# A change to a kernel

A Trainium2 kernel in Tile. Each change is traced through the code before it is run; then its result is given, and at the end why.

## The inputs

From the reference program:

~~~python
D_MODEL = 1024
BATCH = 1
SEQ = 512
DEPTH = 1
N_MEM = 256
N_BRANCH = 4
W_BRANCH = D_MODEL // 2
POOL_WINDOWS = (2, 4, 8, 16)
POOL_GROUP = W_BRANCH // len(POOL_WINDOWS)
DIL_GROUPS = ((128, 1), (512, 4), (2048, 16))
ATT_HEADS = 8
ATT_HEAD_DIM = W_BRANCH // ATT_HEADS
SSM_GROUP = 16
SSM_GROUPS = W_BRANCH // SSM_GROUP
SSM_STATE = 64
SGU_CHUNK = 128
SGU_GROUPS = 4
SGU_GROUP_DIM = W_BRANCH // SGU_GROUPS
X_HEADS = 4
X_HEAD_DIM = 128
D_FF = 4 * D_MODEL
REL_BUCKETS = 32
REL_MAX_DIST = 2048
EPS = 1e-6
NEG_INF = -1e30
N_ATT_COLS = 3 * len(DIL_GROUPS) * W_BRANCH
OFF_POOL = 0
OFF_ATT = OFF_POOL + W_BRANCH
OFF_SSM = OFF_ATT + N_ATT_COLS
OFF_SGU = OFF_SSM + W_BRANCH
OFF_GATE = OFF_SGU + 2 * W_BRANCH
IN_WIDTH = OFF_GATE + N_BRANCH * D_MODEL
kernel_name = 'hybrid_gated_parallel_mixer_block'
~~~

The reference program's inputs, by name, type and shape:

~~~text
x: float32 [1, 512, 1024]
mem: float32 [1, 256, 1024]
rel_bias: float32 [32, 24]
g_mix_pre: float32 [1, 1024]
g_mix_post: float32 [1, 1024]
w_in: float32 [1, 1024, 10752]
gate_b: float32 [1, 4, 1024]
pool_w: float32 [1, 4, 128, 128]
pool_scale: float32 [1, 512]
a_re: float32 [1, 32, 64]
a_im: float32 [1, 32, 64]
log_dt: float32 [1, 32]
b_re: float32 [1, 32, 64, 16]
b_im: float32 [1, 32, 64, 16]
c_re: float32 [1, 32, 16, 64]
c_im: float32 [1, 32, 16, 64]
d_skip: float32 [1, 512]
w_glu: float32 [1, 512, 512]
b_glu: float32 [1, 512]
sgu_ln_g: float32 [1, 512]
sgu_ln_b: float32 [1, 512]
w_s: float32 [1, 4, 128, 128]
b_s: float32 [1, 4, 128]
w_up: float32 [1, 4, 512, 1024]
w_out: float32 [1, 1024, 1024]
g_x_pre: float32 [1, 1024]
g_x_post: float32 [1, 1024]
g_mem: float32 [1, 1024]
w_cq: float32 [1, 1024, 512]
w_ckv: float32 [1, 1024, 1024]
w_co: float32 [1, 512, 1024]
g_ff_pre: float32 [1, 1024]
g_ff_post: float32 [1, 1024]
w_ff1: float32 [1, 1024, 4096]
w_ff2: float32 [1, 4096, 1024]
~~~

## The kernel

This version passes the check below. Parts that the changes do not touch are left out, as marked.

~~~python
from contextlib import ExitStack
import numpy as np
import concourse.bass as bass
import concourse.tile as tile
from concourse import mybir
from concourse._compat import with_exitstack
F32 = mybir.dt.float32
F32R = mybir.dt.float32r
AF = mybir.ActivationFunctionType
ALU = mybir.AluOpType
P = 128
T = 512
D = 1024
EPS = 1e-6
NEG = -1e30
HEADS = 8
NPAIR = 4
NST = 16
NPRE = 5
DILS = (1, 4, 16)
BANDS = (128, 128, 32)
OFF_POOL = 0
OFF_Q = 512
OFF_K = OFF_Q + 1536
OFF_V = OFF_K + 1536
OFF_SSM = 5120
OFF_SGU = OFF_SSM + 512
OFF_GATE = OFF_SGU + 1024
V_GMIX, V_GMEM, V_GATEB, V_POOLS, V_DSK, V_BGLU, V_ARE, V_AIM, V_LDT = 0, 8, 16, 48, 52, 56, 60, 76, 92
NV = 108
R_MIXPOST, R_XPRE, R_XPOST, R_FFPRE, R_FFPOST, R_LN, R_BS = range(7)
C_ID, C_TRI, C_CNT, C_SEL = 0, 128, 256, 320
NC_ = 320 + 512
INV2PI = float(np.float32(1.0 / (2.0 * np.pi)))
MAGIC = float(np.float32(1.5 * 2.0 ** 23))
# ... lines 36 to 38 left out
PI_LIM = float(np.float32(3.1415925))
HALF_PI = float(np.float32(np.pi / 2))
def chunk_order():
    o = [("L", "w_in", OFF_SSM), ("L", "w_in", OFF_SSM + 128), ("L", "w_in", OFF_POOL + 384), ("L", "w_in", OFF_POOL + 256)]
    o += [("L", "w_in", OFF_POOL + 128), ("L", "w_in", OFF_POOL)]
    o += [("R", "w_in", k, OFF_SGU + 512) for k in range(4)]
    o += [("L", "w_in", OFF_SGU + 128 * c) for c in range(4)]
    def gates(b):
        r = []
        for cp in range(4):
            r += [("L", "w_in", OFF_GATE + b * D + 128 * c) for c in (2 * cp, 2 * cp + 1)]
            r += [("U", "w_up", b, cp)]
        return r
    o += gates(0)
    o += [("L", "w_in", OFF_SSM + 256), ("L", "w_in", OFF_SSM + 384)]
    o += gates(3)
    for g in range(3):
        o += [("R", "w_in", k, OFF_V + 512 * g) for k in range(4)]
    for hp in range(NPAIR):
        for g in range(3):
            o += [("L", "w_in", OFF_Q + 512 * g + 128 * hp), ("L", "w_in", OFF_K + 512 * g + 128 * hp)]
    o += [("U", "w_glu", 0, cp) for cp in range(2)]
    o += gates(2)
    o += gates(1)
    early = [("P", "w_ff1", 128 * c) for c in range(NPRE)]
    for h in range(2):
        for k in range(4):
            o += [("R", "w_out", k, 512 * h)]
            if (h, k) in ((0, 1), (0, 2), (0, 3)):
                o += [early.pop(0)]
    o += [("L", "w_ckv", 128 * c) for c in range(4)]
    for k in range(4):
        o += [("R", "w_ckv", k, 512)]
    for c in range(4):
        o += [("L", "w_cq", 128 * c)]
        if c in (1, 3):
            o += [early.pop(0)]
    o += [("R", "w_co", k, 512 * h) for k in range(2) for h in range(2)]
    o += [("L", "w_ff1", 128 * c) for c in range(NPRE, 32)]
    o += [("R", "w_ff2", k, 512 * h) for h in range(2) for k in range(16)]
    return o
def host_chunk(w, d):
    if d[0] in "LP":
        return w[:, d[2]:d[2] + 128].reshape(8, 128, 128).transpose(1, 0, 2)
    if d[0] == "U":
        return w[d[2]][:, d[3] * 256:d[3] * 256 + 256].reshape(4, 128, 2, 128).transpose(1, 2, 0, 3)
    return w[d[2] * 256:d[2] * 256 + 256, d[3]:d[3] + 512].reshape(2, 128, 512).transpose(1, 0, 2)
@with_exitstack
def body(ctx: ExitStack, tc: tile.TileContext, xT, xn, memT, wch, vec, rows, cst, biasT, poolw, wsT, bst, cbd, out):
    nc = tc.nc
    ctx.enter_context(tc.manual_schedule())
    order = chunk_order()
    NGEN = 52
    NBIG = 12
    WB = [NBIG // 2]
    RB = 3
    LA = 3
    PER = 8
    NWARM = 12
    con = ctx.enter_context(tc.tile_pool(name="con", bufs=1))
    wraw = ctx.enter_context(tc.tile_pool(name="wraw", bufs=RB))
    whl = ctx.enter_context(tc.tile_pool(name="whl", bufs=NBIG))
    hp_ = ctx.enter_context(tc.tile_pool(name="hp", bufs=1))
    gen = ctx.enter_context(tc.tile_pool(name="gen", bufs=NGEN))
    sm = ctx.enter_context(tc.tile_pool(name="sm", bufs=24))
    ps = ctx.enter_context(tc.tile_pool(name="ps", bufs=8, space=bass.MemoryType.PSUM))
    act, dve, pool, pe, sp = nc.scalar, nc.vector, nc.gpsimd, nc.tensor, nc.sync
    def G(name, dt=F32, shape=None):
        return gen.tile(shape or [P, 512], dt, name=name, tag="g")
    def S(name, n=16, dt=F32):
        return sm.tile([P, n], dt, name=name, tag="s")
    def bank(name):
        return ps.tile([P, 512], F32, name=name, tag="b")
    def f32(a):
        return a.bitcast(F32)
    def acopy(o, i, scale=1.0):
        act.activation(out=o, in_=i, func=AF.Copy, scale=scale)
    def lo_of(lo, hi, src, scale=1.0):
        if isinstance(scale, float) and scale == 1.0:
            dve.tensor_sub(out=lo, in0=src, in1=f32(hi))
        else:
            dve.scalar_tensor_tensor(out=lo, in0=src, scalar=scale, in1=f32(hi), op0=ALU.mult, op1=ALU.subtract)
    fore, back = [], []
    def tick(ahead=True):
        if ahead:
            pump()
        for q in (fore, back):
            for g in list(q):
                if next(g, "end") == "end":
                    q.remove(g)
    def later(g):
        fore.append(g)
    def now(g):
        if next(g, "end") != "end":
            fore.append(g)
    def finish(g):
        while g in fore or g in back:
            tick()
    def drain():
        while fore:
            tick()
    def split(hi, lo, src, scale=1.0):
        acopy(hi, src, scale)
        yield
        lo_of(lo, hi, src, scale)
        yield
    raws, queue, pre, at = [], [], [], [0, 0, 0, 0]
    def fetch(parts=1):
        raw = wraw.tile([P, 1024], F32, name="wr", tag="wr")
        for i in range(parts):
            c = slice(1024 * i // parts, 1024 * (i + 1) // parts)
            sp.dma_start(out=raw[:, c], in_=wch[at[0]][:, c])
        raws.append(raw)
        at[0] += 1
    def issue(parts=1):
        raw = raws.pop(0)
        if order[at[1]][0] == "P":
            pre.append([])
            for i in range(2):
                c = slice(512 * i, 512 * i + 512)
                hi, lo = G("ph", F32R), G("pl", F32R)
                acopy(hi, raw[:, c])
                dve.tensor_sub(out=lo, in0=raw[:, c], in1=f32(hi))
                pre[-1].append((hi, lo))
            at[1] += 1
            return
        hi = whl.tile([P, 1024], F32R, name="wh", tag="w")
        lo = whl.tile([P, 1024], F32R, name="wl", tag="w")
        for i in range(parts):
            c = slice(1024 * i // parts, 1024 * (i + 1) // parts)
            acopy(hi[:, c], raw[:, c])
            dve.tensor_sub(out=lo[:, c], in0=raw[:, c], in1=f32(hi[:, c]))
        queue.append((hi, lo))
        at[1] += 1
    def pump():
        if at[1] < len(order) and (order[at[1]][0] == "P" or len(queue) < min(LA, WB[0] - at[3])):
            while len(raws) < 1:
                fetch()
            issue()
        while at[0] < min(len(order), at[1] + RB - 1):
            fetch()
    def chunk(*d, keep=0):
        while order[at[2]][0] == "P":
            at[2] += 1
        assert order[at[2]] == d, (order[at[2]], d)
        at[2] += 1
        at[3] = keep
        while not queue:
            pump()
        at[3] = keep + 1
        hi, lo = queue.pop(0)
        v, n = {"L": ("p (k c) -> p k c", {"k": 8}), "U": ("p (c k m) -> p c k m", {"c": 2, "k": 4}),
                "R": ("p (k c) -> p k c", {"k": 2})}[d[0]]
        return hi.rearrange(v, **n), lo.rearrange(v, **n)
    def mm3(o, lh, ll, rh, rl, start, stop):
        pe.matmul(out=o, lhsT=lh, rhs=rh, start=start, stop=False)
        pe.matmul(out=o, lhsT=lh, rhs=rl, start=False, stop=False)
        pe.matmul(out=o, lhsT=ll, rhs=rh, start=False, stop=stop)
    def proj(d, ah, al, n=T):
        wh, wl = chunk(*d)
        b = bank("pj")
        for k in range(8):
            mm3(b[:, :n], wh[:, k], wl[:, k], ah(k), al(k), k == 0, k == 7)
            if k == 3 and n == T:
                tick()
        tick()
        return b
    ct = con.tile([P, NC_], F32, name="ct")
    vt = con.tile([P, NV], F32, name="vt")
    ident = ct[:, C_ID:C_ID + 128]
    ones = con.tile([P, P], F32, name="ones")
    mhalf = con.tile([P, 16], F32, name="mhalf")
    mone = con.tile([P, 16], F32, name="mone")
    econ = con.tile([P, 16], F32, name="econ")
    rs0 = con.tile([P, 4], F32, name="rs0")
    selr = con.tile([16, 512], F32R, name="selr")
    gbh = con.tile([P, 32], F32, name="gbh")
    bgh = con.tile([P, 4], F32, name="bgh")
    hh = hp_.tile([P, 8, T], F32R, name="hh", tag="hh")
    hl = hp_.tile([P, 8, T], F32R, name="hl", tag="hl")
    def kth(t):
        return lambda k: t[:, k]
    def gx(k):
        return vt[:, V_GMIX + k:V_GMIX + k + 1]
    xk = [G("xk") for k in range(8)]
    xh = [G("xh", F32R) for k in range(8)]
    xl = [G("xl", F32R) for k in range(8)]
    PIECES = (slice(0, 256), slice(256, 512), slice(512, 1024))
    pair = [wraw.tile([P, 1024], F32, name="wr", tag="wr") for _ in range(2)]
    sp.dma_start(out=vt, in_=vec)
    for n, c in enumerate(PIECES):
        for j in range(2):
            sp.dma_start(out=pair[j][:, c], in_=wch[j][:, c])
            sp.dma_start(out=xk[2 * n + j], in_=xT[:, 2 * n + j])
    for k in (6, 7):
        sp.dma_start(out=xk[k], in_=xT[:, k])
    at[0] = 2
    fetch()
    sp.dma_start(out=ct, in_=cst)
    dve.memset(ones, 1.0)
    dve.memset(mhalf, -0.5)
    dve.memset(mone, -1.0)
    dve.memset(econ, float(np.float32(np.e)))
    acopy(rs0, ones[:, 0:4])
    wu = bank("wu")
    for _ in range(NWARM):
        pe.matmul(out=wu[:, 0:P], lhsT=ones, rhs=ones, start=True, stop=True)
    def xsplit(k):
        acopy(xh[k], xk[k], gx(k))
        lo_of(xl[k], xh[k], xk[k], gx(k))
    pair_hl = [[whl.tile([P, 1024], F32R, name=n, tag="w") for n in ("wh", "wl")] for _ in range(2)]
    for n, c in enumerate(PIECES):
        for j in range(2):
            hi, lo = pair_hl[j]
            acopy(hi[:, c], pair[j][:, c])
            xsplit(2 * n + j)
            dve.tensor_sub(out=lo[:, c], in0=pair[j][:, c], in1=f32(hi[:, c]))
    for k in (6, 7):
        xsplit(k)
    at[1] = at[2] = 2
    def rstd(o, ss, n, scale):
        v = S("var")
        dve.tensor_scalar(out=v[:, :n], in0=ss, scalar1=scale, scalar2=EPS, op0=ALU.mult, op1=ALU.add)
        pool.tensor_tensor(out=o, in0=v[:, :n], in1=mhalf[:, :n], op=ALU.pow)
    def rstd1(o, ms, e):
        v = S("var")
        pool.tensor_scalar(out=v[:, 0:1], in0=ms, scalar1=e, scalar2=None, op0=ALU.add)
        pool.tensor_tensor(out=o, in0=v[:, 0:1], in1=mhalf[:, 0:1], op=ALU.pow)
    def sums(b, acc, nt):
        for i in range(nt):
            pe.matmul(out=b[:, i:i + 1], lhsT=acc[:, i * P:(i + 1) * P], rhs=ones[:, 0:1], start=True, stop=True)
    def spread(b, nt, rs):
        rstd(rs[:, :nt], b[:, :nt], nt, 1.0 / D)
        dg = G("dg")
        for i in range(nt):
            dve.tensor_scalar(out=dg[:, i * P:(i + 1) * P], in0=ident, scalar1=rs[:, i:i + 1], scalar2=None, op0=ALU.mult)
        return dg
    def spread_mm(r, dg, nt):
        for i in range(nt):
            pe.matmul(out=r[:, i * P:(i + 1) * P], lhsT=ones, rhs=dg[:, i * P:(i + 1) * P], start=True, stop=True)
    mag = con.tile([P, NST], F32, name="mag")
    Mc = con.tile([P, NST, 9], F32, name="Mc")
    Ms = con.tile([P, NST, 9], F32, name="Ms")
    Cp = [G(f"Cp{i}", F32, [P, 8, 2, 32]) for i in range(2)]
    EC = G("EC", F32, [P, NST, 32])
    ES = G("ES", F32, [P, NST, 32])
    def ts(o, a, s1, op0, s2=None, op1=None):
        if s2 is None:
            pool.tensor_scalar(out=o, in0=a, scalar1=s1, scalar2=None, op0=op0)
        else:
            pool.tensor_scalar(out=o, in0=a, scalar1=s1, scalar2=s2, op0=op0, op1=op1)
    def tt(o, a, b, op):
        pool.tensor_tensor(out=o, in0=a, in1=b, op=op)
    MUL, ADD, SUB = ALU.mult, ALU.add, ALU.subtract
    seeded = []
    def ssm_params():
        wk = G("wk", F32, [P, 32, 16])
        ids = iter(range(32))
        def N():
            return wk[:, next(ids)]
        are, aim, ldt = (vt[:, c:c + 16] for c in (V_ARE, V_AIM, V_LDT))
        lre, dt, a, th = N(), N(), N(), N()
# ... lines 301 to 321 left out
        tt(ab, ab, kf, ADD)
        act.activation(out=Ms.rearrange("p j l -> p (j l)"), in_=ang, func=AF.Sin)
        act.activation(out=Mc.rearrange("p j l -> p (j l)"), in_=ab, func=AF.Sin)
        act.activation(out=hs, in_=hs, func=AF.Sin)
        yield
        pool.memset(EC[:, :, 0:1], 1.0)
        pool.memset(ES[:, :, 0:1], 0.0)
        tmp = G("stmp", F32, [P, NST, 32])
        for lv in range(5):
# ... lines 331 to 340 left out
            if lv > 1:
                yield
        seeded.append(True)
        yield
        tt(mag, econ, a, ALU.pow)
# ... lines 346 to 379 left out
        for _ in range(26):
# ... lines 381 to 394 left out
    u_t, ust, gy = {}, {}, {}
    def ssm_u(i, b, r=None, wait=0):
        u = G("u")
        if r is None:
# ... lines 399 to 402 left out
        for _ in range(wait):
# ... lines 404 to 418 left out
    def ssm_tile(j):
        i, q = divmod(j, 4)
        raw = G("braw", F32, [96, 2, 128])
        sp.dma_start(out=raw, in_=bst[:, j])
# ... lines 423 to 426 left out
        bs = G("bs", F32R, [96, 2, 128])
# ... lines 428 to 441 left out
        br, bi = bank("br"), bank("bi")
        U = ust.pop(j)
# ... lines 444 to 447 left out
        dve.tensor_mul(out=a, in0=br, in1=C)
        dve.tensor_mul(out=d_, in0=br, in1=Sn)
        yield
        dve.tensor_mul(out=b_, in0=bi, in1=Sn)
        dve.tensor_mul(out=c_, in0=bi, in1=C)
        yield
        dve.tensor_add(out=a, in0=a, in1=b_)
# ... lines 455 to 475 left out
        yield
        while len(seeded) < 2:
            yield
        y = bank("y")
# ... lines 480 to 489 left out
        g = G(f"gy{i}")
        act.activation(out=g, in_=t, func=AF.Gelu_apprx_tanh)
        gy[i] = g
        yield
    def ssm():
        live, wait = [], 10
        j = 0
        while j < NST or live:
            if j < NST and wait <= 0 and j in ust and seeded:
                live.append(ssm_tile(j))
                j += 1
                wait = PER
            wait -= 1
            for g in list(live):
                if next(g, "end") == "end":
                    live.remove(g)
            yield
    def branch():
        return [G(f"bh{k}", F32R) for k in range(4)], [G(f"bl{k}", F32R) for k in range(4)]
# ... lines 509 to 514 left out
        for _ in range(wait):
            yield
        cur, sh = s0, 1
        while sh < w:
            nx = G("p1")
            dve.tensor_add(out=nx[:, sh:], in0=cur[:, sh:], in1=cur[:, :T - sh])
            acopy(nx[:, :sh], cur[:, :sh])
            cur, sh = nx, sh * 2
            yield
        p = G("pp")
        dve.scalar_tensor_tensor(out=p, in0=cur, scalar=1.0 / w, in1=s0, op0=MUL, op1=SUB)
        dve.tensor_mul(out=cur[:, :16], in0=cur[:, :16], in1=ct[:, C_CNT + 16 * g:C_CNT + 16 * g + 16])
        yield
        dve.tensor_sub(out=p[:, :16], in0=cur[:, :16], in1=s0[:, :16])
        for _ in range(6):
            yield
        o = bank("po")
        pe.matmul(out=o, lhsT=pw[:, g], rhs=p, start=True, stop=True)
        yield
        yield from split(pa[0][g], pa[1][g], o, vt[:, V_POOLS + g:V_POOLS + g + 1])
    def first_pair():
        bs = [bank(f"f{j}") for j in range(2)]
        for k in range(8):
            for j in range(2):
                hi, lo = (t[:, P * k:P * k + P] for t in pair_hl[j])
                mm3(bs[j], hi, lo, xh[k], xl[k], k == 0, k == 7)
        return bs
    def first(i):
        wh, wl = chunk(*order[i])
        b = bank(f"f{i}")
        for k in range(8):
            mm3(b, wh[:, k], wl[:, k], xh[k], xl[k], k == 0, k == 7)
            if k == 3:
                tick()
        tick()
        return b
    def start():
        acc = [G("acc"), G("acc")]
        for k in range(8):
            sq = acc[k] if k < 2 else G("sq")
            act.activation(out=sq, in_=xk[k], func=AF.Square)
            if k > 1:
                dve.tensor_add(out=acc[k % 2], in0=acc[k % 2], in1=sq)
            if k == 3:
                issue()
        dve.tensor_add(out=acc[0], in0=acc[0], in1=acc[1])
        next(params)
        yield
        yield
        yield
        sb = bank("ssq")
        sums(sb, acc[0], 4)
        dg = spread(sb, 4, rs0)
        back.append(params)
        yield
        yield
        r = bank("rb")
        spread_mm(r, dg, 4)
        R = G("R")
        acopy(R, r)
        yield
        hk = {}
        def h_(k):
            hk[k] = G("hk")
            dve.scalar_tensor_tensor(out=hk[k], in0=xk[k], scalar=gx(k), in1=R, op0=MUL, op1=MUL)
            acopy(hh[:, k], hk[k])
        def l_(k):
            lo_of(hl[:, k], hh[:, k], hk.pop(k))
        now(ssm_u(0, fb[0], R))
        h_(0)
        yield
        now(ssm_u(1, fb[1], R, 14))
        h_(1)
        l_(0)
        back.append(ssm())
        acopy(selr, ct[0:16, C_SEL:C_SEL + 512])
        yield
        for k in range(2, 9):
            if k < 8:
                h_(k)
            l_(k - 1)
            if 2 <= k < 6:
                while fb[k] is None:
                    yield
                pg.append(pool_group(5 - k, fb[k], R, k * 2))
                now(pg[-1])
            yield
    pg = []
    params = ssm_params()
    next(params)
    st_gen = start()
    fb = [None] * 6
    fb[0], fb[1] = first_pair()
    next(st_gen)
    sp.dma_start(out=pw, in_=poolw)
    back.append(st_gen)
    for i in range(2, 6):
        fb[i] = first(i)
    dve.tensor_scalar(out=gbh, in0=vt[:, V_GATEB:V_GATEB + 32], scalar1=0.5, scalar2=None, op0=MUL)
    dve.tensor_scalar(out=bgh, in0=vt[:, V_BGLU:V_BGLU + 4], scalar1=0.5, scalar2=None, op0=MUL)
    def row(r, n=D, off=0):
        t = [G("row") for _ in range(n // 512)]
        for i, x in enumerate(t):
            sp.dma_start(out=x, in_=rows[r, off + 512 * i:off + 512 * i + 512].partition_broadcast(P))
        return t
    ln = row(R_LN)
    bs_row = row(R_BS, 512)[0]
    wsm = G("wsm", F32, [P, 4, 128])
    sp.dma_start(out=wsm, in_=wsT)
    vf = {}
    def seg(a, i):
        return lambda k: a[:, k, P * i:P * i + P]
    def xseg(a, i):
        return lambda k: a[k][:, P * i:P * i + P]
    def stride4(a, r):
        return lambda k: a[:, k].rearrange("p (l r) -> p r l", r=4)[:, r]
    def natural(descs, cols, sink):
        banks, n = [None] * len(cols), len(descs)
        for c, d in enumerate(descs):
            wh, wl = chunk(*d)
            for i, (ah, al) in enumerate(cols):
                if c == 0:
                    banks[i] = bank("nat")
                for kk in range(2):
                    k = 2 * c + kk
                    mm3(banks[i], ah(k), al(k), wh[:, kk], wl[:, kk], k == 0, k == 2 * n - 1)
                if i % 2 == 1:
                    tick()
                if c == n - 1:
                    later(sink(i, banks[i]))
    def sgu_v(i, b):
        v = G(f"vf{i}")
        act.activation(out=v, in_=b, func=AF.Gelu_apprx_tanh, scale=rs0[:, i:i + 1])
        yield
        st, mv, rs = S("st"), S("mv"), S("rs")
# ... lines 650 to 657 left out
        yield
    natural([("R", "w_in", k, OFF_SGU + 512) for k in range(4)], [(xseg(xh, i), xseg(xl, i)) for i in range(4)], sgu_v)
    finish(st_gen)
    tri = ct[:, C_TRI:C_TRI + 128]
    dve.tensor_mul(out=wsm, in0=wsm, in1=tri.unsqueeze(1).to_broadcast([P, 4, 128]))
    da = branch()
    def sgu_u(c, b):
        ug = G("ug")
        act.activation(out=ug, in_=b, func=AF.Gelu_apprx_tanh)
        yield
        while len(vf) < 4:
            yield
        for _ in range(8 + 3 * c):
            yield
        sv = bank("sv")
        for i in range(4):
            pe.matmul(out=sv[:, P * i:P * i + P], lhsT=vf[i][:, P * c:P * c + P], rhs=wsm[:, c], start=True, stop=True)
        yield
        t = G("svt")
        dve.tensor_add(out=t.rearrange("p (n t) -> p n t", n=4), in0=sv.rearrange("p (n t) -> p n t", n=4),
                       in1=bs_row[:, P * c:P * c + P].unsqueeze(1).to_broadcast([P, 4, P]))
        yield
        dve.tensor_mul(out=t, in0=t, in1=ug)
        yield
        yield from split(da[0][c], da[1][c], t)
    for c in range(4):
        later(sgu_u(c, proj(("L", "w_in", OFF_SGU + 128 * c), kth(hh), kth(hl))))
    merged = {}
    def gates(bi, br, last=None):
        bh, bl = br
        for cp in range(4):
            gt = {}
            def gate(c, b):
                gt[c] = G("gt")
                act.activation(out=gt[c], in_=b, func=AF.Tanh, scale=0.5, bias=gbh[:, 8 * bi + c:8 * bi + c + 1])
                yield
            def up(c, b, gt):
                if c not in merged:
                    merged[c] = G(f"mg{c}")
                    dve.scalar_tensor_tensor(out=merged[c], in0=gt[c], scalar=1.0, in1=b, op0=ADD, op1=MUL)
                    yield
                    return
                dve.scalar_tensor_tensor(out=gt[c], in0=gt[c], scalar=1.0, in1=b, op0=ADD, op1=MUL)
                yield
                dve.tensor_add(out=merged[c], in0=merged[c], in1=gt[c])
                yield
                if last:
                    yield from last(c)
            for c in (2 * cp, 2 * cp + 1):
                later(gate(c, proj(("L", "w_in", OFF_GATE + bi * D + 128 * c), kth(hh), kth(hl))))
            wh, wl = chunk("U", "w_up", bi, cp)
            for cc in range(2):
                b = bank("up")
                for k in range(4):
                    mm3(b, wh[:, cc, k], wl[:, cc, k], bh[k], bl[k], k == 0, k == 3)
                tick()
                later(up(2 * cp + cc, b, gt))
    for g in pg:
        finish(g)
    gates(0, pa)
    for i in (2, 3):
        later(ssm_u(i, proj(("L", "w_in", OFF_SSM + 128 * i), kth(hh), kth(hl))))
    gates(3, da)
    WB[0] = NBIG // 2 - 3
    V = {}
    for g in range(3):
        def sink(i, b, g=g):
            if i % 2 == 0:
                t = whl.tile([P, 1024], F32, name=f"V{g}{i}", tag="w")
                V[g, i], V[g, i + 1] = t[:, 0:512], t[:, 512:1024]
            acopy(V[g, i], b)
            yield
        natural([("R", "w_in", k, OFF_V + 512 * g) for k in range(4)],
                [(seg(hh, i), seg(hl, i)) if g == 0 else (stride4(hh, i), stride4(hl, i)) for i in range(4)], sink)
    att, stats, sums_ = {}, [], {}
    def attention(hp, q, k, bias):
        if hp % 2 == 0:
            stats.append((S("stA", 32), S("stB", 32)))
        stA, stB = stats[hp // 2]
        units = [(h, i) for i in range(4) for h in range(2)]
        Lt, Pt, PTb, PTt = {}, {}, {}, {}
        o_ = {}
        def qk(i):
            lo = 0 if i else 128
            s = slice(P * i, P * i + P)
            for h in range(2):
                Lt[2 * i + h] = bank("L")
            for g in range(3):
                for h in range(2):
                    e = slice(64 * h, 64 * h + 64)
                    L = Lt[2 * i + h]
                    if g == 0:
                        ks = slice(P * (i - 1) + lo, P * (i - 1) + lo + 256)
                        for n, (a, b) in enumerate(((0, 0), (0, 1), (1, 0))):
                            pe.matmul(out=L[:, lo:lo + 256], lhsT=q[0][a][e, s], rhs=k[0][b][e, ks], start=n == 0, stop=n == 2)
                    else:
                        pe.matmul(out=L[:, 128 + 128 * g:256 + 128 * g], lhsT=q[g][e, s], rhs=k[g][e, s], start=True, stop=True)
        def parts(u):
            h, i = units[u]
            for st, sl in ((stA, slice(0 if i else 128, 256)), (stB, slice(256, 512))):
                c = 8 * i + 4 * (hp % 2) + h
                yield sl, st[:, c:c + 1], st[:, c + 2:c + 3]
        def mx(u):
            L, Pm = Lt.pop(u), G("Pm")
            Pt[u] = Pm
            for sl, nm, _ in parts(u):
                dve.tensor_tensor_reduce(out=Pm[:, sl], in0=L[:, sl], in1=bias[units[u][0]][:, sl], scale=-1.0, scalar=1e38,
                                         op0=ADD, op1=ALU.min, accum_out=nm)
        def ex(u):
            Pm = Pt[u]
            for sl, nm, s in parts(u):
                act.activation(out=Pm[:, sl], in_=Pm[:, sl], func=AF.Exp, scale=-1.0, bias=nm, accum_out=s)
        def tr(u):
            Pm = Pt.pop(u)
            b = PTb[u] = bank("PT")
            for s in range(0 if units[u][1] else 128, 512, 128):
                pe.transpose(out=b[:, s:s + 128], in_=Pm[:, s:s + 128], identity=ident)
        def ev(u):
            lo = 0 if units[u][1] else 128
            b, o = PTb.pop(u), G("PTs")
            PTt[u] = o
            if u % 2:
                dve.tensor_copy(out=o[:, lo:], in_=b[:, lo:])
            else:
                acopy(o[:, lo:], b[:, lo:])
        def pv(i):
            if i == 0:
# ... lines 785 to 787 left out
            for n, (O, v) in enumerate((("A", (0, i - 1)), ("A", (0, i)), ("B", (1, i)), ("B", (2, i)))):
                if n == 0 and i == 0:
                    continue
                for h in range(2):
# ... lines 792 to 810 left out
    def join(hp, stA, stB):
# ... lines 812 to 824 left out
        A = stA.rearrange("p (n k c) -> p n k c", k=2, c=2)
        B = Bs.rearrange("p (n k c) -> p n k c", k=2, c=2)
# ... lines 827 to 835 left out
        yield
        act.activation(out=e, in_=e, func=AF.Exp)
        tt(z3[:, 0], e4[:, :, 0], A[:, :, 1], MUL)
        tt(z3[:, 1], e4[:, :, 1], B[:, :, 1], MUL)
# ... lines 840 to 856 left out
        yield
        wr = G("wr", F32R, [16, 512])
        acopy(wr, x3[0:16])
        yield
        for n in range(2):
            oAs, oBs = sums_.pop(hp + n)
            rA, rB = bank("rA"), bank("rB")
            pe.matmul(out=rA, lhsT=selr[:, 256 * n:256 * n + 128], rhs=wr, start=True, stop=True)
            pe.matmul(out=rB, lhsT=selr[:, 256 * n + 128:256 * n + 256], rhs=wr, start=True, stop=True)
            yield
            dve.tensor_mul(out=oAs, in0=oAs, in1=rA)
# ... lines 868 to 872 left out
    def qk_in(o, n, b, g, sc):
        if g == 0:
            o[n] = G("qh", F32R), G("ql", F32R)
            yield from split(*o[n], b, sc)
            return
        t = G("qk")
        o[n] = t
        acopy(t.rearrange("c (r p) -> c p r", r=4), b.rearrange("c (p r) -> c p r", r=4), sc)
        yield
    for hp in range(NPAIR):
        q, k = {}, {}
        for g in range(3):
            for o, off, sc in ((q, OFF_Q, 0.125), (k, OFF_K, 1.0)):
                later(qk_in(o, g, proj(("L", "w_in", off + 512 * g + 128 * hp), kth(hh), kth(hl)), g, sc))
        def run(hp=hp, q=q, k=k):
            bias = []
            for h in range(2):
                t = G("bias")
                sp.dma_start(out=t, in_=biasT[2 * hp + h])
                bias.append(t)
            yield
            yield
            yield from attention(hp, q, k, bias)
        back.append(run())
    while len(gy) < 4:
        tick()
    ga = branch()
    for i in range(4):
        later(split(ga[0][i], ga[1][i], gy[i]))
    tick()
    tick()
    ca = branch()
    def glu(c, b):
        t = G("gl")
        act.activation(out=t, in_=b, func=AF.Tanh, scale=0.5, bias=bgh[:, c:c + 1])
        yield
        dve.scalar_tensor_tensor(out=t, in0=t, scalar=1.0, in1=gy[c], op0=ADD, op1=MUL)
        yield
        yield from split(ca[0][c], ca[1][c], t, 0.5)
    for cp in range(2):
        wh, wl = chunk("U", "w_glu", 0, cp)
        for cc in range(2):
            b = bank("glu")
            for k in range(4):
                mm3(b, wh[:, cc, k], wl[:, cc, k], ga[0][k], ga[1][k], k == 0, k == 3)
            tick()
            later(glu(2 * cp + cc, b))
    gates(2, ca)
    while back:
        tick()
    WB[0] = NBIG // 2
    ba = branch()
    for i in range(4):
        later(split(ba[0][i], ba[1][i], att[i]))
    tick()
    tick()
    mh = [G(f"mh{k}", F32R, [P, 2, 256]) for k in range(4)]
    ml = [G(f"ml{k}", F32R, [P, 2, 256]) for k in range(4)]
    def memk(t):
        return lambda k: t[k // 2][:, k % 2]
    def memseg(t, i):
        return lambda k: t[k // 2][:, k % 2, P * i:P * i + P]
    def mem_norm():
        mk = []
        for kp in range(4):
            t = G("mk", F32, [P, 2, 256])
            sp.dma_start(out=t, in_=memT[:, 2 * kp:2 * kp + 2])
            mk.append(t)
        yield
        sqs = []
        for kp in range(4):
            sq = G("msq", F32, [P, 2, 256])
            act.activation(out=sq, in_=mk[kp], func=AF.Square)
            sqs.append(sq)
            if kp % 2:
                yield
# ... lines 949 to 963 left out
        R = G("R")
# ... lines 965 to 975 left out
    mem_gen = mem_norm()
    back.append(mem_gen)
    mgh = [G(f"mgh{c}", F32R) for c in range(8)]
    mgl = [G(f"mgl{c}", F32R) for c in range(8)]
    gates(1, ba, lambda c: split(mgh[c], mgl[c], merged[c], 0.5))
    x_t = {}
    for i in range(4):
        for h in range(2):
            t = G(f"x{i}{h}")
            sp.dma_start(out=t, in_=xn[:, i, 512 * h:512 * h + 512])
            x_t[i, h] = t
    yg, ssd = {}, {}
    RD = float(D) ** -0.5
    def half_ms(s, h, t):
        act.activation(out=G("sqj"), in_=t, func=AF.Square, scale=RD, accum_out=s[:, h:h + 1])
        if h == 0:
            ts(s[:, 2:3], s[:, 0:1], EPS, ADD)
    def half0(i, b, g_post):
        ssd[i] = S("ss")
        yg[i] = G("yg")
        half_ms(ssd[i], 0, b)
        dve.tensor_mul(out=yg[i], in0=b, in1=g_post[0])
        yield
    def norm1(i, b, g_post):
        s, rs = ssd[i], S("rs")
        half_ms(s, 1, b)
        y1 = G("yg1")
        dve.tensor_mul(out=y1, in0=b, in1=g_post[1])
        rstd1(rs[:, 0:1], s[:, 1:2], s[:, 2:3])
        yield
        for h, y in enumerate((yg.pop(i), y1)):
            dve.scalar_tensor_tensor(out=x_t[i, h], in0=y, scalar=rs[:, 0:1], in1=x_t[i, h], op0=MUL, op1=ADD)
    def next_h(i, b, g_post, g_pre, th, tl, slack):
# ... lines 1009 to 1020 left out
        for _ in range(slack):
            yield
        bs = []
        for h in range(2):
            b = bank("ht")
            for k in range(4):
                pe.transpose(out=b[:, P * k:P * k + P], in_=hn[h][:, P * k:P * k + P], identity=ident)
            bs.append(b.rearrange("p (k t) -> p k t", k=4))
        yield
        sl = [(slice(None), slice(4 * h, 4 * h + 4), slice(P * i, P * i + P)) for h in range(2)]
        for h in range(2):
            acopy(th[sl[h]], bs[h])
        for h in range(2):
            dve.tensor_sub(out=tl[sl[h]], in0=bs[h], in1=f32(th[sl[h]]))
        yield
    h2h = hp_.tile([P, 8, T], F32R, name="h2h", tag="hh")
    h2l = hp_.tile([P, 8, T], F32R, name="h2l", tag="hl")
    gpost, gpre = row(R_MIXPOST), row(R_XPRE)
    def lk(t, i):
        return lambda k: t[k][:, P * i:P * i + P]
    natural([("R", "w_out", k, 0) for k in range(4)], [(lk(mgh, i), lk(mgl, i)) for i in range(4)], lambda i, b: half0(i, b, gpost))
    ng, nb = [], [None] * 4
    def out_mm(i, c, w):
        if c == 0:
            nb[i] = bank("nat")
        for kk in range(2):
            k = 2 * c + kk
            mm3(nb[i], lk(mgh, i)(k), lk(mgl, i)(k), w[0][:, kk], w[1][:, kk], k == 0, k == 7)
# ... lines 1049 to 1055 left out
    for i in range(4):
        for c in range(2):
            out_mm(i, 2 + c, held[c])
        tick()
        ng.append(next_h(i, nb[i], gpost, gpre, h2h, h2l, 2))
        now(ng[i])
    kT = [G(f"kT{c}", F32R, [P, 2, 256]) for c in range(4)]
    def kT_in(c, b):
        yield from split(kT[c][:, 0], kT[c][:, 1], b[:, :256])
    finish(mem_gen)
    for c in range(4):
        later(kT_in(c, proj(("L", "w_ckv", 128 * c), memk(mh), memk(ml), 256)))
    vm = {}
    def vm_in(i, b):
        vm[i] = G(f"vh{i}", F32R), G(f"vl{i}", F32R)
        yield from split(*vm[i], b)
# ... lines 1072 to 1074 left out
    def cross(c, s, b):
# ... lines 1076 to 1081 left out
        L = bank("cL")
# ... lines 1083 to 1086 left out
        dve.tensor_reduce(out=st[:, 0:2], in_=L.rearrange("p (i m) -> p i m", i=2), axis=mybir.AxisListType.X, op=ALU.max)
        dve.tensor_scalar(out=st[:, 2:4], in0=st[:, 0:2], scalar1=-xsc, scalar2=None, op0=MUL)
        yield
        Pm = G("cP")
        sl = [slice(256 * ii, 256 * ii + 256) for ii in range(2)]
        for ii in range(2):
            act.activation(out=Pm[:, sl[ii]], in_=L[:, sl[ii]], func=AF.Exp, scale=xsc, bias=st[:, 2 + ii:3 + ii],
                           accum_out=st[:, 4 + ii:5 + ii])
        yield
        dve.reciprocal(out=st[:, 6:8], in_=st[:, 4:6])
        for ii in range(2):
            dve.tensor_scalar(out=Pm[:, sl[ii]], in0=Pm[:, sl[ii]], scalar1=st[:, 6 + ii:7 + ii], scalar2=None, op0=MUL)
        yield
        tb = bank("cT")
        for m in range(2):
            for ii in range(2):
                pe.transpose(out=tb[:, 256 * m + P * ii:256 * m + P * ii + P], in_=Pm[:, 256 * ii + P * m:256 * ii + P * m + P],
                             identity=ident)
        yield
        ph, pl = G("cph", F32R), G("cpl", F32R)
        acopy(ph, tb)
        lo_of(pl, ph, tb)
        yield
        o = bank("co")
        for m in range(2):
            vh, vl = (t[:, P * c:P * c + P] for t in vm[m])
            ms = slice(256 * m, 256 * m + 256)
            mm3(o[:, 0:256], vh, vl, ph[:, ms], pl[:, ms], m == 0, m == 1)
        yield
        hs = slice(256 * s, 256 * s + 256)
        acopy(och[c][:, hs], o[:, 0:256])
        lo_of(ocl[c][:, hs], och[c][:, hs], o[:, 0:256])
        yield
    cg = {}
    for cp in range(2):
        held = [chunk("L", "w_cq", 256 * cp + 128 * c, keep=c) for c in range(2)]
        for s in range(2):
            finish(ng[2 * s])
            finish(ng[2 * s + 1])
            for cc in range(2):
                c = 2 * cp + cc
                wh, wl = held[cc]
                b = bank("pj")
                hs = slice(256 * s, 256 * s + 256)
                for k in range(8):
                    mm3(b[:, 0:256], wh[:, k], wl[:, k], h2h[:, k, hs], h2l[:, k, hs], k == 0, k == 7)
                tick()
                cg[c, s] = cross(c, s, b)
                later(cg[c, s])
    h3h = hp_.tile([P, 8, T], F32R, name="h3h", tag="hh")
    h3l = hp_.tile([P, 8, T], F32R, name="h3l", tag="hl")
# ... lines 1138 to 1140 left out
    for s in range(2):
        bb = {}
        for kp in range(2):
# ... lines 1144 to 1147 left out
            for i in (2 * s, 2 * s + 1):
                for h in range(2):
                    if kp == 0:
                        bb[i, h] = bank("nat")
                    wh, wl = held[2 * kp + h]
                    for kk in range(2):
                        k = 2 * kp + kk
                        mm3(bb[i, h], lk(och, i)(k), lk(ocl, i)(k), wh[:, kk], wl[:, kk], k == 0, k == 3)
                    tick(h == 1)
                if kp:
                    now(half0(i, bb[i, 0], gpost))
                    ng.append(next_h(i, bb[i, 1], gpost, gpre, h3h, h3l, 3))
                    now(ng[i])
    NF = 4
    f, fsp = {}, {}
    def ff_in(c, b):
        r, t = G("fr"), G(f"f{c}")
        act.activation(out=r, in_=b, func=AF.Relu)
        yield
        dve.tensor_mul(out=t, in0=r, in1=b)
        yield
        if c < NF:
            fsp[c] = G(f"fh{c}", F32R), G(f"fl{c}", F32R)
            yield from split(*fsp[c], t)
        else:
            f[c] = t
    hb = [bank("pj") for c in range(NPRE)]
    for s in (slice(0, 256), slice(256, 512)):
        for i in range(s.start // P, s.stop // P):
            finish(ng[i])
        for c in range(NPRE):
            for k in range(8):
                wh, wl = (w[:, P * (k % 4):P * (k % 4) + P] for w in pre[c][k // 4])
                mm3(hb[c][:, s], wh, wl, h3h[:, k, s], h3l[:, k, s], k == 0, k == 7)
                if k % 4 == 3:
                    tick(k == 7)
            if s.start:
                later(ff_in(c, hb[c]))
    for c in range(NPRE, 32):
        later(ff_in(c, proj(("L", "w_ff1", 128 * c), kth(h3h), kth(h3l))))
    gpost = row(R_FFPOST)
    fh = hp_.tile([P, 8, T], F32R, name="fh", tag="hh")
    fl = hp_.tile([P, 8, T], F32R, name="fl", tag="hl")
    drain()
    done_ = [0]
    def ring(upto):
        while done_[0] < min(64, 2 * upto):
            k = done_[0]
            if k % 32 >= NF:
                acopy(fh[:, k % 8], f[k % 32])
                lo_of(fl[:, k % 8], fh[:, k % 8], f[k % 32])
            done_[0] += 1
    def fk(n, k, i):
        t = fsp[k][n] if k < NF else (fh, fl)[n][:, k % 8]
        return t[:, P * i:P * i + P]
# ... lines 1203 to 1225 left out
        for _ in norm1(i, banks[i], gpost):
# ... lines 1227 to 1229 left out
def _buckets(n):
    exact = 16
    nf = np.maximum(n, 1).astype(np.float32)
    large = exact + (np.log(nf / exact) / np.log(2048 / exact) * (32 - exact)).astype(np.int32)
    large = np.minimum(large, 31)
    return np.where(n < exact, n, large).astype(np.int32)
# ... lines 1236 to 1242 left out
    wch = np.empty((len(order), P, 1024), f32)
    for i, d in enumerate(order):
        wch[i] = host_chunk(w[d[1]], d).reshape(P, 1024)
    def cols(v):
        return v.reshape(-1, P).T
# ... lines 1248 to 1266 left out
    bias = np.empty((HEADS, P, 512), f32)
# ... lines 1268 to 1293 left out
def kernel(**inputs):
# ... lines 1295 to 1299 left out
    for k, v in arrays.items():
        feed["in_" + k] = v
        args[k] = nc.dram_tensor("in_" + k, v.shape, F32, kind="ExternalInput").ap()
    out = nc.dram_tensor("out_0_dram", (T, D), F32, kind="ExternalOutput").ap()
# ... lines 1304 to 1308 left out
~~~

## The check

Each version is built for the chip and then run in the instruction-level simulator with its race detector on. The run must end, and the outputs must be finite and agree with the reference within bounds. A version can fail by a data race, a semaphore race, a deadlock, NaN or inf, wrong values, a read of memory that it has not written, or a refusal by the build. The simulator fills memory that was never written with NaN and refuses most reads of bytes that still belong to an earlier tile. Tile gives a tile its slot at its first write; tiles of one tag take their slots in the order in which the code first writes them, while other ready work may be reordered; a deadlock over slots is found when the kernel is built. The race detector takes semaphore waits and drains, with what follows from them, as order. Queue order serves between TensorE's matmuls and transposes, except in the row-tile case below; on another engine it does not order a compute instruction's write after an earlier compute instruction's read, whatever the distance. It also counts as data races, when nothing orders them, two engines on one PSUM bank and 32-partition quadrant, reads included; two matmuls from different row tiles of one tiling mode into one bank and quadrant; and two Pool instructions in which different Q7 cores both read or both write the same 16 partitions, the cores being counted from each operand's start partition. A wait on an engine's compute instruction covers its earlier compute instructions. Most reads of SBUF or PSUM bytes last written under another tensor's name are refused, padding included.

## Change 1, to the kernel above

~~~diff
--- before.py
+++ after.py
@@ -57,8 +57,8 @@
     for hp in range(NPAIR):
         for g in range(3):
             o += [("L", "w_in", OFF_Q + 512 * g + 128 * hp), ("L", "w_in", OFF_K + 512 * g + 128 * hp)]
-    o += [("U", "w_glu", 0, cp) for cp in range(2)]
-    o += gates(2)
+    ahead = gates(2)
+    o += ahead[:2] + [("U", "w_glu", 0, cp) for cp in range(2)] + ahead[3:5] + [ahead[2]] + ahead[5:]
     o += gates(1)
     early = [("P", "w_ff1", 128 * c) for c in range(NPRE)]
     for h in range(2):
@@ -71,7 +71,7 @@
         o += [("R", "w_ckv", k, 512)]
     for c in range(4):
         o += [("L", "w_cq", 128 * c)]
-        if c in (1, 3):
+        if c in (1, 2):
             o += [early.pop(0)]
     o += [("R", "w_co", k, 512 * h) for k in range(2) for h in range(2)]
     o += [("L", "w_ff1", 128 * c) for c in range(NPRE, 32)]
@@ -224,16 +224,19 @@
     xh = [G("xh", F32R) for k in range(8)]
     xl = [G("xl", F32R) for k in range(8)]
     PIECES = (slice(0, 256), slice(256, 512), slice(512, 1024))
-    pair = [wraw.tile([P, 1024], F32, name="wr", tag="wr") for _ in range(2)]
+    four = [[t[:, c] for c in PIECES] for t in (wraw.tile([P, 1024], F32, name="wr", tag="wr") for _ in range(3))]
+    g0, g1 = G("wr0"), G("wr1")
+    four.append([g0[:, 0:256], g0[:, 256:512], g1])
     sp.dma_start(out=vt, in_=vec)
     for n, c in enumerate(PIECES):
-        for j in range(2):
-            sp.dma_start(out=pair[j][:, c], in_=wch[j][:, c])
-            sp.dma_start(out=xk[2 * n + j], in_=xT[:, 2 * n + j])
-    for k in (6, 7):
-        sp.dma_start(out=xk[k], in_=xT[:, k])
-    at[0] = 2
-    fetch()
+        ks = (2 * n, 2 * n + 1) if n < 2 else (4, 5, 6, 7)
+        for j in range(4):
+            if j % 2 and j // 2 < len(ks):
+                sp.dma_start(out=xk[ks[j // 2]], in_=xT[:, ks[j // 2]])
+            sp.dma_start(out=four[j][n], in_=wch[j][:, c])
+        for k in ks[2:]:
+            sp.dma_start(out=xk[k], in_=xT[:, k])
+    at[0] = 4
     sp.dma_start(out=ct, in_=cst)
     dve.memset(ones, 1.0)
     dve.memset(mhalf, -0.5)
@@ -246,16 +249,18 @@
     def xsplit(k):
         acopy(xh[k], xk[k], gx(k))
         lo_of(xl[k], xh[k], xk[k], gx(k))
-    pair_hl = [[whl.tile([P, 1024], F32R, name=n, tag="w") for n in ("wh", "wl")] for _ in range(2)]
+    four_hl = [[whl.tile([P, 1024], F32R, name=n, tag="w") for n in ("wh", "wl")] for _ in range(4)]
     for n, c in enumerate(PIECES):
-        for j in range(2):
-            hi, lo = pair_hl[j]
-            acopy(hi[:, c], pair[j][:, c])
-            xsplit(2 * n + j)
-            dve.tensor_sub(out=lo[:, c], in0=pair[j][:, c], in1=f32(hi[:, c]))
-    for k in (6, 7):
-        xsplit(k)
-    at[1] = at[2] = 2
+        ks = (2 * n, 2 * n + 1) if n < 2 else (4, 5, 6, 7)
+        for j in range(4):
+            hi, lo = four_hl[j]
+            acopy(hi[:, c], four[j][n])
+            if j % 2 == 0 and j // 2 < len(ks):
+                xsplit(ks[j // 2])
+            dve.tensor_sub(out=lo[:, c], in0=four[j][n], in1=f32(hi[:, c]))
+        for k in ks[2:]:
+            xsplit(k)
+    at[1] = at[2] = 4
     def rstd(o, ss, n, scale):
         v = S("var")
         dve.tensor_scalar(out=v[:, :n], in0=ss, scalar1=scale, scalar2=EPS, op0=ALU.mult, op1=ALU.add)
@@ -532,12 +537,14 @@
         pe.matmul(out=o, lhsT=pw[:, g], rhs=p, start=True, stop=True)
         yield
         yield from split(pa[0][g], pa[1][g], o, vt[:, V_POOLS + g:V_POOLS + g + 1])
-    def first_pair():
-        bs = [bank(f"f{j}") for j in range(2)]
+    def first_four(beside):
+        bs = [bank(f"f{j}") for j in range(4)]
         for k in range(8):
-            for j in range(2):
-                hi, lo = (t[:, P * k:P * k + P] for t in pair_hl[j])
+            for j in range(4):
+                hi, lo = (t[:, P * k:P * k + P] for t in four_hl[j])
                 mm3(bs[j], hi, lo, xh[k], xl[k], k == 0, k == 7)
+            if k in (5, 6):
+                next(beside)
         return bs
     def first(i):
         wh, wl = chunk(*order[i])
@@ -556,11 +563,10 @@
             if k > 1:
                 dve.tensor_add(out=acc[k % 2], in0=acc[k % 2], in1=sq)
             if k == 3:
+                fetch()
                 issue()
         dve.tensor_add(out=acc[0], in0=acc[0], in1=acc[1])
         next(params)
-        yield
-        yield
         yield
         sb = bank("ssq")
         sums(sb, acc[0], 4)
@@ -604,11 +610,11 @@
     next(params)
     st_gen = start()
     fb = [None] * 6
-    fb[0], fb[1] = first_pair()
     next(st_gen)
+    fb[:4] = first_four(st_gen)
     sp.dma_start(out=pw, in_=poolw)
     back.append(st_gen)
-    for i in range(2, 6):
+    for i in range(4, 6):
         fb[i] = first(i)
     dve.tensor_scalar(out=gbh, in0=vt[:, V_GATEB:V_GATEB + 32], scalar1=0.5, scalar2=None, op0=MUL)
     dve.tensor_scalar(out=bgh, in0=vt[:, V_BGLU:V_BGLU + 4], scalar1=0.5, scalar2=None, op0=MUL)
@@ -683,14 +689,19 @@
     for c in range(4):
         later(sgu_u(c, proj(("L", "w_in", OFF_SGU + 128 * c), kth(hh), kth(hl))))
     merged = {}
-    def gates(bi, br, last=None):
+    def gate_pair(bi, cp):
+        gt = {}
+        def gate(c, b):
+            gt[c] = G("gt")
+            act.activation(out=gt[c], in_=b, func=AF.Tanh, scale=0.5, bias=gbh[:, 8 * bi + c:8 * bi + c + 1])
+            yield
+        for c in (2 * cp, 2 * cp + 1):
+            later(gate(c, proj(("L", "w_in", OFF_GATE + bi * D + 128 * c), kth(hh), kth(hl))))
+        return gt
+    def gates(bi, br, last=None, ahead=None):
         bh, bl = br
         for cp in range(4):
-            gt = {}
-            def gate(c, b):
-                gt[c] = G("gt")
-                act.activation(out=gt[c], in_=b, func=AF.Tanh, scale=0.5, bias=gbh[:, 8 * bi + c:8 * bi + c + 1])
-                yield
+            gt = ahead[cp] if ahead and cp < 2 else gate_pair(bi, cp)
             def up(c, b, gt):
                 if c not in merged:
                     merged[c] = G(f"mg{c}")
@@ -703,8 +714,6 @@
                 yield
                 if last:
                     yield from last(c)
-            for c in (2 * cp, 2 * cp + 1):
-                later(gate(c, proj(("L", "w_in", OFF_GATE + bi * D + 128 * c), kth(hh), kth(hl))))
             wh, wl = chunk("U", "w_up", bi, cp)
             for cc in range(2):
                 b = bank("up")
@@ -894,6 +903,7 @@
             yield
             yield from attention(hp, q, k, bias)
         back.append(run())
+    ahead = [gate_pair(2, 0)]
     while len(gy) < 4:
         tick()
     ga = branch()
@@ -917,7 +927,8 @@
                 mm3(b, wh[:, cc, k], wl[:, cc, k], ga[0][k], ga[1][k], k == 0, k == 3)
             tick()
             later(glu(2 * cp + cc, b))
-    gates(2, ca)
+    ahead.append(gate_pair(2, 1))
+    gates(2, ca, ahead=ahead)
     while back:
         tick()
     WB[0] = NBIG // 2
@@ -1106,6 +1117,7 @@
         ph, pl = G("cph", F32R), G("cpl", F32R)
         acopy(ph, tb)
         lo_of(pl, ph, tb)
+        yield
         yield
         o = bank("co")
         for m in range(2):
~~~

### Trace

1. Hunks in order.
 - `chunk_order`: gates(2) interleaved with the two `w_glu` chunks; the fifth early P chunk moves from after cq3 to after cq2.
 - Load: `pair` becomes `four`, three `wr` tiles plus `g0`, `g1` under tag "g"; `at[0] = 4`, and the bare `fetch()` goes.
 - Split: `four_hl`, eight tiles of tag "w"; `at[1] = at[2] = 4`.
 - `first_four(beside)`: four PSUM banks, with `next(beside)` at k 5 and 6.
 - `start`: `fetch()` before `issue()`, two yields removed.
 - Call site: `next(st_gen)` first, `fb[:4]`, loop over 4 and 5.
 - `gate_pair`, `gates(..., ahead)` and two early calls: tag "g" tiles `gt`, PSUM "pj".
 - `cross`: one more yield before bank "co".

2. Chunk order against consumption. With gates(2) = L0 L1 U0 L2 L3 U1 L4 L5 U2 L6 L7 U3, the new list is L0 L1 glu0 glu1 L2 L3 U0 U1 L4 L5 U2 L6 L7 U3. The body takes `gate_pair(2, 0)` (L0 L1), glu 0 and 1, `gate_pair(2, 1)` (L2 L3), then in `gates` cp 0 takes U0, cp 1 takes U1, cp 2 takes L4 L5 U2, cp 3 the rest. `assert order[at[2]] == d` holds throughout. `wch` is filled from the same list, so the data follow.

3. P chunks: three in the `w_out` part, two at c 1 and 2, five in all, equal to NPRE. `chunk` skips a P in `at[2]`, and `while not queue: pump()` issues through one, so `chunk("w_cq", 384)` still finds its entry. `pre[c]` keeps its order because `early.pop(0)` does.

4. Loading. n=0: ks (0,1); j=1 loads xk0, j=3 loads xk1. n=1: xk2, xk3. n=2: ks (4,5,6,7); j=1 xk4, j=3 xk5, then `ks[2:]` gives 6 and 7. `four[3]` is `g0[:, 0:256]`, `g0[:, 256:512]`, `g1` of 512 columns, matching PIECES widths 256, 256, 512. Every byte read by `acopy(hi[:, c], four[j][n])` is loaded first under the same tile.

5. Splitting: j=0 and j=2 give `xsplit(ks[0])`, `xsplit(ks[1])`; at n=2, 6 and 7 follow. Each k is split once. `vt`, needed by `gx`, is the first DMA. The operands are SBUF on ScalarE and VectorE, which both may read and write.

6. Does the fourth `wr` fetch cycle? Three `wr` slots hold chunks 0 to 2. `fetch()` in `start` writes a fourth, which must await the last reads of the first tile. Those copies and subtractions are all emitted before `start` runs, and they depend only on DMAs queued earlier on SP, so the wait ends. Counters: `at[0]` 4 to 5, `raws` has one entry, `issue()` takes chunk 4, `at[1]` 5. order[4] is the pool chunk at 128, not a P, so it goes to `queue`, and `first(4)` asks for exactly order[4].

7. Tag "w": 12 slots. `four_hl` takes 8 and the issue two more, 10. The next issue is in the first tick of `first(4)`, after every read of `four_hl` by `first_four` is emitted. No slot waits on a later instruction.

8. Generator timing. `next(st_gen)` stops at the single yield before `bank("ssq")`. At k=5 `sums` and `spread` are emitted and `params` goes to `back`; at k=6 the second yield is reached. After `back.append(st_gen)`, tick 1 does `rb` and `R`, tick 2 `ssm_u(0, fb[0], R)`, tick 3 `ssm_u(1, ...)`, tick 4 k=2 with fb[2]. `fb[:4]` is assigned before any tick, keeps length 6 and is the list that `start` closes over. Before the change eight ticks led to the same place: yields, ssq on tick 3, rb on tick 5, k=2 on tick 8. So `natural` starts at the same state of `st_gen`, and `while fb[k] is None` covers 4 and 5.

9. `params` now has four ticks by then rather than five, and runs ahead of `st_gen` within a tick. Its consumers test `seeded` and `len(seeded) < 2`, so one tick later is harmless as far as printed; parts of `ssm_params`, `ssm_tile` and `ssm_u` are left out.

10. PSUM early. f0 to f3, ssq, and `wu` whose last matmul is past: six. In tick 1: f0 to f4, ssq whose read by `rstd` is already emitted, rb: seven of eight. With f5, rb has been read into `R`, so six f banks at most besides releases. Interleaved groups k by k: each group has its own bank, and the Trainium skill's PSUM page says `first_mm` clears only the bank it writes, so four open groups, and `sums` in a fifth, keep their sums.

11. PE order: `sums` sits at k=5, before the matmuls of k=6 and 7. It waits on squares and adds of all `xk`, on `rs0`-independent data, and on `ones`. None of those depends on a PE instruction after k=5, so TensorE does not block itself. `spread` reads `ident` from `ct`, loaded by SP before the extra fetch.

12. `gate_pair`: `gt` is per call, and the `gate` closure fills that dict. `up` for cp 0 reads `gt[c]` many ticks after; for the last pair in the ordinary path `later(gate)` precedes `later(up)` in `fore`, and `proj` for the second gate is followed by a tick before `up` is queued. `ahead[cp]` for cp 0 and 1 matches the pairs, and bias columns `8 * bi + c` use bi 2. The gates read `hh`, `hl`, which stay until `h2h` is written far later.

13. Tag "g" around glu: two more tiles live (L0 L1's `gt`), then four rather than two at U0. At glu the printed residents are 8 `merged`, 4 `gy`, 8 `ga`, up to 8 `ca`, 2 `gt`, that is 30 of 52, plus q/k, bias and probability tiles of unfinished head pairs. Once `gate_pair(2, 1)` runs, the last glu matmuls that read `ga` are emitted, releasing 8, and its gy readers follow, so four `gt` there sit under the glu peak. The peak itself rises by two, with attention up to four ticks further along. The attention total cannot be formed, since parts of `attention`, `join` and the ssm tiles are left out; a slot deadlock is possible but not shown.

14. "pj" banks here: each is released by `gate` at the next tick, as short a hold as the `qk_in` use beside attention. `WB[0]` is 3 and `at[3]` becomes 1, so two queued pairs plus the current one use six "w" slots beside the six `V` tiles: exactly 12.

15. `cross`: the extra yield keeps `ph`, `pl` one tick longer, about two "g" tiles, and holds no new bank since `tb` is already read. Printed residents in the cq loop: pre 20, x_t 8, kT 4, vm 4, that is 36, plus och/ocl rising to 8 as temporaries drain. The P issued one place earlier changes the instant by about one tick. The co loop's wait for `cg` is in lines left out; `cg` is stored per (c, s) and Tile tracks the data dependence only if writes are emitted first.

16. Weighing: indices, counters, banks and first writes all close. The riskiest new access is `fetch()` into the fourth `wr` tile, closed by the splits of `four[0]` being emitted before it. What remains is slot pressure in tag "g" near glu and cross, which would be met as a build-time deadlock. The forecast is that the version passes.

Verdict before the run: it passes the check (chance of passing: 77 in 100).

### Result

The version passed the check. It also gave the right result on a Trainium2 chip.

## Why change 1 passed

A near version read memory that it had not written, or went out of bounds:

~~~text
RuntimeError: Attempt to read data for sbuf tensor bl0_4754 (id: 733) accessed memory that's potentially conflicting with
  - qk_4137 (line 107, id: 644)
  - wr_4656 (line 107, id: 713)
~~~

From that version to this one:

~~~diff
--- before.py
+++ after.py
@@ -59,5 +59,5 @@
             o += [("L", "w_in", OFF_Q + 512 * g + 128 * hp), ("L", "w_in", OFF_K + 512 * g + 128 * hp)]
     ahead = gates(2)
-    o += ahead[:2] + [("U", "w_glu", 0, cp) for cp in range(2)] + ahead[2:]
+    o += ahead[:2] + [("U", "w_glu", 0, cp) for cp in range(2)] + ahead[3:5] + [ahead[2]] + ahead[5:]
     o += gates(1)
     early = [("P", "w_ff1", 128 * c) for c in range(NPRE)]
@@ -702,5 +702,5 @@
         bh, bl = br
         for cp in range(4):
-            gt = ahead if cp == 0 and ahead else gate_pair(bi, cp)
+            gt = ahead[cp] if ahead and cp < 2 else gate_pair(bi, cp)
             def up(c, b, gt):
                 if c not in merged:
@@ -904,5 +904,5 @@
             yield from attention(hp, q, k, bias)
         back.append(run())
-    ahead = gate_pair(2, 0)
+    ahead = [gate_pair(2, 0)]
     while len(gy) < 4:
         tick()
@@ -928,4 +928,5 @@
             tick()
             later(glu(2 * cp + cc, b))
+    ahead.append(gate_pair(2, 1))
     gates(2, ca, ahead=ahead)
     while back:
~~~

The tightest place is the distance between the `glu` generators that write `ca` and the first `w_up` matmuls of `gates(2, ca, ahead=ahead)` that read it. Dependences follow emission order, so each `ca` write must be emitted before its read; that rule comes from the code and the message.

`glu` needs four ticks: Tanh, multiply, then `acopy(hi, src, scale)` and `lo_of` in `split`. The last one is queued after its own `tick()`. `ahead.append(gate_pair(2, 1))` then runs two `proj` calls of two ticks each: four, exactly enough for `ca[1][3]`, with none spare. In the kernel before the change, the two gate projections at cp 0 gave the same four.

In the near version the pair was already done (`gt = ahead if cp == 0 and ahead`), so U0 followed glu with no tick between. By then `glu(0)` had three ticks: `bh0` written, `bl0` not. `mm3` reads `bh[0]` first, then `bl[0]`, and the message names `bl0_4754`. The message does not name the branch, but of the branch tiles only `ca` has fewer ticks before its reads in the near version than in the one that passed, so the tile is `ca`'s. `qk_4137` and `wr_4656` are likely older tiles of tag "g" on those bytes.

The chunk order `ahead[3:5] + [ahead[2]]` has to match the moved projections.

The trace in hindsight. The forecast was right, but no step closed the real risk. Step 2 set out the sequence glu, L2 L3, U0 without asking why L2 L3 stands there. Step 12 counted the ticks for `gt` only.

Step 16 claims more than the trace checked in "indices, counters, banks and first writes all close": this holds for the version, but the first writes of `ca` were never tested. They take four ticks and get four. Its "riskiest new access", the fourth `wr` fetch, was not the tight place; step 15 stated the emission rule, yet for `cg` only.

The result settles the tag "g" doubt of step 13 and the left-out readers of steps 9 and 15 for this version. Steps 9, 13 and 15 rested partly on left-out lines; step 15's "about one tick" was a guess.

To carry over. When projections that tick a generator scheduler are moved ahead of other work, count the ticks left between each generator that writes a tile and the matmul that reads it, the last-queued generator included.
